# A change to a kernel

A Trainium2 kernel in raw Bass. Each change is traced through the code before it is run; then its result is given, and at the end why.

## The inputs

From the reference program:

~~~python
D_MODEL = 1024
BATCH = 1
SEQ = 256
DEPTH = 1
N_BRANCH = 4
BRANCH_W = D_MODEL // 2
DN_HEADS = 4
DN_DK = BRANCH_W // DN_HEADS
DN_DV = BRANCH_W // DN_HEADS
DN_CHUNK = 64
CONV_W = 4
GM_GROUPS = 4
GM_CH = BRANCH_W // GM_GROUPS
GM_CHUNK = 128
SW_HEADS = 8
SW_KV_HEADS = 2
SW_HD = BRANCH_W // SW_HEADS
SW_WINDOW = 128
SW_BLOCK = 128
MEM_LEN = 256
XM_HEADS = 4
XM_HD = BRANCH_W // XM_HEADS
EPS = 1e-6
NEG_INF = -1e30
IN_SPLITS = [
    3 * BRANCH_W,
    BRANCH_W,
    DN_HEADS,
    DN_HEADS,
    2 * BRANCH_W,
    BRANCH_W,
    SW_HEADS * SW_HD,
    SW_KV_HEADS * SW_HD,
    SW_KV_HEADS * SW_HD,
    BRANCH_W,
    XM_HEADS * XM_HD,
    BRANCH_W,
    N_BRANCH * D_MODEL,
]
D_IN = sum(IN_SPLITS)
DEPTH_2 = 2
N_MIXERS = 2
RMS_EPS = 1e-6
FFN_HIDDEN = 2816
Q_BLOCK = 128
NEG = -1e30
MLA_HEADS = 16
MLA_Q_LORA = 384
MLA_KV_LORA = 256
MLA_NOPE = 64
MLA_ROPE = 32
MLA_V = 64
ROPE_THETA = 10000.0
NSA_HEADS = 16
NSA_GROUPS = 4
NSA_QK = 64
NSA_V = 64
def setup_inputs(seed=0):
    out = dict(first_inputs(seed))
    for name, value in second_inputs(seed + 1).items():
        if name != "x":
            out[name + "_2"] = value
    return out
def setup_inputs(seed=0):
    import zlib
    import numpy as np
    out = dict(_drawn_inputs(seed))
    spreads = {}
    factors = {'norm_mem': 5.956,
     'sinks': 6.086,
     'ffn_norm_a_2': 8.0,
     'mix_norm_2': 8.0,
     'ffn_norm_b_2': 8.0,
     'final_norm_2': 32.648,
     'mla_q_norm_2': 8.0,
     'mla_kv_norm_2': 8.0,
     'nsa_cmp_pos_k_2': 22.44,
     'nsa_cmp_pos_v_2': 30.912,
     'rel_bias_2': 4.884}
    for name, (base, spread) in spreads.items():
        noise = np.random.default_rng([zlib.crc32(name.encode()), seed]).standard_normal(out[name].shape)
        drawn = base * np.exp(spread * noise) if base else spread * noise
        out[name] = __import__('jax').numpy.asarray(drawn.astype(out[name].dtype))
    for name, factor in factors.items():
        out[name] = (out[name] * factor).astype(out[name].dtype)
    return out
~~~

## The kernel

This version passes the check below. Parts that the changes do not touch are left out, as marked.

~~~python
import numpy as np
from contextlib import ExitStack
import concourse.bass as bass
from concourse import mybir
F32 = mybir.dt.float32
F32R = mybir.dt.float32r
ALU = mybir.AluOpType
ACT = mybir.ActivationFunctionType
AX = mybir.AxisListType
P = 128
S = 256
TT = S // P
D = 1024
KC = D // P
TW = 2048
CW = TW // KC
# ... lines 17 to 24 left out
SW_H, SW_KV, SW_D, SW_WIN = 8, 2, 64, 128
XM_H = 4
MLA_H, MLA_QL, MLA_KVL, MLA_N, MLA_R, MLA_V = 16, 384, 256, 64, 32, 64
# ... lines 28 to 32 left out
PAIRS = TT * DN_H
# ... lines 34 to 36 left out
def plan():
    t = ["mk0", "mk1", "mv0", "mv1"]
    t += ["xmq0", "xmq1", "xmz0", "xmz1"]
    t += ["swq0", "swq1", "swkv", "swz0", "swz1"]
    t += ["gmv0", "gmv1", "gmu0", "gmu1", "gmz0", "gmz1"]
# ... lines 42 to 63 left out
GATE_AND_UP = {f"f{f}{part}{i}" for f in range(4) for part in "gu" for i in range(FT)}
USED = {"ba": KC * P, "ng": KC * P, "uq0": 1536, "uq1": 1536, "uq2": 1536}
# ... lines 66 to 90 left out
def constants():
# ... lines 92 to 94 left out
    def put(name, a):
        con[:, CON[name]:CON[name] + a.shape[1]] = a
    put("ident", (i == j) * 1.0)
    put("upto", (j <= i) * 1.0)
    put("ones", np.ones((P, P)))
    dist = P + j - np.arange(2 * P)[None, :]
    put("causal", np.where(dist >= 0, 0.0, NEG))
    put("window", np.where((dist >= 0) & (dist < SW_WIN), 0.0, NEG))
    put("rowok", (j + P * np.arange(TT)[None, :] >= CMP_L - 1) * 1.0)
    half = MLA_R // 2
    inv = np.float32(10000.0) ** (-np.arange(half, dtype=np.float32) * np.float32(2.0) / MLA_R)
    ang = np.arange(S, dtype=np.float32)[None, :] * inv[:, None].astype(np.float32)
    put("cos", np.tile(np.cos(ang), (8, 1)))
    put("sin", np.tile(np.concatenate([np.sin(ang), -np.sin(ang)]), (4, 1)))
# ... lines 109 to 121 left out
    return con, level.reshape(P, LEVELS * P), hot
def lay_out(a):
    def cols(w, c0, n=CW):
        k = w.shape[0] // P
        return w[:, c0:c0 + n].reshape(k, P, n).transpose(1, 0, 2).reshape(P, k * n)
    def narrow(w, c0, n):
        return cols(np.concatenate([w[:, c0:c0 + n], np.zeros((D, P - n), np.float32)], axis=1), 0, P)
# ... lines 129 to 142 left out
    def put(name, t):
        stream[TILE[name], :, :t.shape[1]] = t
    for j in range(2):
        rows = slice(512 * j, 512 * j + 512)
        put(f"mk{j}", cols(mkv, CW * j))
        put(f"mv{j}", cols(mkv[rows], BW, 512))
        for name, o in (("xmq", o_xq), ("swq", o_sq), ("gmu", o_uv), ("gmz", o_gz)):
            put(f"{name}{j}", cols(w_in, o + CW * j))
        for name, o in (("xmz", o_xz), ("swz", o_sz), ("gmv", o_uv + BW), ("dnz", o_z)):
            put(f"{name}{j}", cols(w_in[rows], o, 512))
    put("swkv", cols(w_in, o_sk))
    put("ba", narrow(w_in, o_b, 2 * DN_H))
    for j in range(6):
        put(f"dn{j}", cols(w_in, o_qkv + CW * j))
    for n in range(NBR):
        for h in range(2):
            for g in range(2):
                put(f"gate{n}{h}{g}", cols(w_in[512 * g:512 * g + 512], o_g + D * n + 512 * h, 512))
            put(f"up{n}{h}", cols(a["w_up"][0, n], 512 * h, 512))
    for j in range(4):
        for name, w in (("out", a["w_out"]), ("mlao", a["mla_w_o_2"]), ("nsao", a["nsa_w_o_2"])):
            put(f"{name}{j}", cols(w[0][512 * (j % 2):512 * (j % 2) + 512], 512 * (j // 2), 512))
        put(f"nq{j}", cols(win_n, CW * j))
    for f in range(4):
        ab, l = "ab"[f % 2], f // 2
        g, u, d = (a[f"ffn_{ab}_w_{x}_2"][l] for x in ("gate", "up", "down"))
        for i in range(FT):
            put(f"f{f}g{i}", cols(g, CW * i))
            put(f"f{f}u{i}", cols(u, CW * i))
            put(f"f{f}d{i}", cols(d[CW * i:CW * (i + 1)], 0, D))
    put("mlain0", cols(win_m, 0))
    put("mlain1", cols(win_m, CW))
    rope = win_m[:, 640:672]
    last = np.concatenate([win_m[:, 512:640], np.zeros((D, 64), np.float32), rope, rope[:, 16:],
                           rope[:, :16]], axis=1)
# ... lines 178 to 184 stand in the diff
    put("uk", cols(np.ascontiguousarray(kv[:, :, 0]).reshape(MLA_KVL, D), 0, D))
    put("uv", cols(np.ascontiguousarray(kv[:, :, 1]).reshape(MLA_KVL, D), 0, D))
    for n, name in enumerate(("nkc", "nvc", "nks", "nvs", "nkw", "nvw")):
        put(name, cols(win_n, D + CW * n))
    put("ng", narrow(win_n, 2560, 3 * NSA_H))
    vec = np.zeros((P, NVEC), np.float32)
    for name, v in (("pre", a["norm_pre"][0]), ("mem", a["norm_mem"][0]), ("fa0", a["ffn_norm_a_2"][0]),
                    ("fa1", a["ffn_norm_a_2"][1]), ("mx0", a["mix_norm_2"][0]), ("mx1", a["mix_norm_2"][1]),
                    ("fb0", a["ffn_norm_b_2"][0]), ("fb1", a["ffn_norm_b_2"][1]),
                    ("qn", a["mla_q_norm_2"][0]), ("kvn", a["mla_kv_norm_2"][0]),
                    ("conv", a["conv_w"][0])):
        v = v.reshape(-1, P).T
        vec[:, VEC[name]:VEC[name] + v.shape[1]] = v
    row = np.zeros((P, NROW), np.float32)
    for name, v in (("onorm", a["dn_norm"][0]), ("gmn", a["gm_norm"][0]), ("bs", a["spatial_b"][0].reshape(-1)),
                    ("dtb", np.tile(a["dt_bias"][0], TT)), ("alog", np.tile(a["a_log"][0], TT)),
                    ("sink", a["sinks"][0])):
# ... lines 202 to 204 left out
    tok = lambda v: v[0].reshape(TT, P, D).transpose(1, 0, 2)
    blk = lambda w: w[0].reshape(CMP_L // 2, P, P).transpose(1, 0, 2).reshape(P, TW)
    pos = lambda p: p[0].reshape(CMP_L // 2, P).T
    tbl = np.full((BUCKETS + 1, NSA_H), NEG, np.float32)
    tbl[:BUCKETS] = a["rel_bias_2"]
    arrays = {
        "stream": stream, "x": tok(a["x"]), "mem": tok(a["mem"]), "row": row, "con": con,
# ... lines 212 to 220 left out
def build(nc, A, out):
    ctx = ExitStack()
    with ctx:
# ... lines 224 to 292 left out
        dn = carve(scr, [("cin", 3120), ("cact", 3072), ("tok", 3072), ("kb", 1024), ("rw", 512),
# ... lines 294 to 297 left out
        mlc = carve(late, [("rot", 512), ("kr", 512)], 1280)
        ml_turned = [r3(ml["y"][:, 1024 * n:1024 * n + 1024], 4) for n in range(2)]
# ... lines 300 to 339 left out
        def split_low_half(dve, t, half):
# ... lines 341 to 343 left out
            ins = nc.vector.tensor_tensor(low_of(t, c), raw[t % SLOTS][:, c], high_of(t, c).bitcast(F32),
# ... lines 345 to 351 left out
        class Chain:
            def __init__(self, eng, name):
                self.eng, self.sem, self.n = eng, s_(name), 0
            def mark(self, ins):
                ins.then_inc(self.sem, 1)
                self.n += 1
            def link(self, ins):
                self.mark(ins)
# ... lines 360 to 428 left out
        def updated(name, part=PARTS - 1):
            return PARTS * UPDATES.index(name) + part + 1
# ... lines 431 to 459 left out
        def pool_norm(pool, ch, name, tiles=range(TT)):
# ... lines 461 to 472 left out
        def pool_first_part(pool, ch, name, t, count):
            pool.wait_ge(squared, count)
            part = part_mean[name][:, 2 * t:2 * t + 1]
            ch.mark(nc.gpsimd.tensor_scalar(part, part, 1.0, EPS, ALU.mult, ALU.add))
# ... lines 477 to 515 left out
        def pe_late_turn(pe, name, t, chunks, part):
            pe.wait_ge(x_ready, updated(NORM_OF[name], part))
# ... lines 518 to 604 left out
        def pe_plain(pe, name, kind, after=None, acts=NT_):
# ... lines 606 to 620 left out
        HALVES = ["mv0", "gmv0", "out2", "mlao0", "mlao2", "nsao0", "nsao2"]
# ... lines 622 to 688 left out
        xm_v = [with_ones(xm["v"], t, XM_H, P) for t in range(TT)]
        sw_v_ = [with_ones(sw["v"], t, SW_KV, SW_D) for t in range(TT)]
        ml_v_ = [with_ones(v, 0, MLA_H, MLA_V) for v in (mls["v0"], ml["v1"])]
# ... lines 692 to 696 left out
        sw_qs, ns_qs = stacked(sw_queries, SW_H), stacked(ns_queries, NSA_H)
# ... lines 698 to 700 left out
        for h in range(XM_H):
            UNITS.append(dict(products=[(xm["q"][:, S * h:S * h + S], xm["k"][:, S * h:S * h + S])],
                              v=[v[:, h, :] for v in xm_v], d=P, causal=False, mask=None, scale=P ** -0.5))
        for h in range(SW_H):
            kv = h // (SW_H // SW_KV)
            UNITS.append(dict(products=[(sw_qs[:, h, :], k[:, kv, :]) for k in sw_ks],
                              v=[v[:, kv, :] for v in sw_v_], d=64, causal=True, mask=window, scale=SW_D ** -0.5))
        for h in range(MLA_H):
            UNITS.append(dict(products=[(r3(ml["q"], MLA_H)[:, h, :], r3(ml["k"], MLA_H)[:, h, :])],
# ... lines 710 to 717 left out
        XM0, SW0 = 0, XM_H
        MLA0 = SW0 + SW_H
        NSA0 = MLA0 + MLA_H
# ... lines 721 to 727 left out
        neg_sink = tiny(SW_H)
        def out_at(a):
            if a < SW0:
# ... lines 731 to 794 left out
        def pe_units(pe, first, n, lead, ready, fill=None, y=None):
# ... lines 796 to 814 left out
            def values(a):
                u = UNITS[a]
                pe.wait_ge(at_copied[a % 2], a // 2 + 1)
                if a >= SW0:
# ... lines 819 to 831 left out
            for a in range(first, first + n + 3):
                if a in (first + 2, first + 3):
                    lead(a - first - 2)
# ... lines 835 to 845 left out
                    values(a - 3)
                c, odd = divmod(a - (first + n - 2 * KC) - 7, 2)
                if y and odd == 0 and 0 <= c < KC - 2:
                    heads_here(pe, y, c)
                    pe_y(pe, y, c)
        def copy_probs(eng, a):
            w = cols_of(UNITS[a], 0).stop
            eng.wait_ge(at_turned, a + 1)
            if a >= 2:
                eng.wait_ge(at_out, a - 1)
            if a % 2 == 0:
                ins = nc.scalar.activation(at_p[0][:, 0:w], ps[2][:, 0:w], ACT.Copy)
# ... lines 858 to 864 stand in the diff
                if first <= a - 2 < first + n:
                    copy_probs(act, a - 2)
                if a < first + n:
                    u, b, r = UNITS[a], a % 3, a % RING
                    act.wait_ge(at_max, a + 1)
                    if a >= 3:
                        act.wait_ge(at_turned, a - 2)
                    if sinks:
                        if a >= first + RING:
                            act.wait_ge(at_read, 2 * ((a - RING) // 2) + 2)
                        at = TT * (a % 2)
                        nc.scalar.activation(at_sinkexp[a // 2 % 3][:, at:at + TT], at_nm[r], ACT.Exp,
                                             bias=row[:, ROW["sink"] + a - first:ROW["sink"] + a - first + 1])
                    src = at_s[b] if u["causal"] else ps[a % 2]
                    for t in (1, 0):
                        c = cols_of(u, t)
                        last = nc.scalar.activation(at_s[b][:, c], src[:, c], ACT.Exp,
# ... lines 882 to 887 stand in the diff
            for name in splits:
                act_step(act, name)
            if y:
                act_y(act, y, 3)
        def dve_scores(dve, ch, a, sinks):
            u, b, r = UNITS[a], a % 3, a % RING
            dve.wait_ge(at_scored, a + 1)
            if a >= 3:
                dve.wait_ge(at_turned, a - 2)
            if not u["causal"]:
                for t in (1, 0):
                    ch.mark(nc.vector.tensor_reduce(at_mx[r][:, t:t + 1], ps[a % 2][:, cols_of(u, t)], AX.X, ALU.max))
                return
            for t in (1, 0):
                c = cols_of(u, t)
                m = u["mask"] if t == 1 else u["mask"][:, P:2 * P]
                scale = q_negscale[:, t:t + 1] if u["scale"] is None else -u["scale"]
                most = neg_sink[:, a - SW0:a - SW0 + 1] if sinks else 3e38
                last = nc.vector.tensor_tensor_reduce(at_s[b][:, c], ps[a % 2][:, c], m, scale, most, ALU.add, ALU.min,
                                                      at_nm[r][:, t:t + 1])
            last.then_inc(at_max, 1)
        def dve_single_units(dve, ch, first, n, evac, lead, last_loads):
# ... lines 910 to 916 stand in the diff
                    dve.wait_ge(at_out, e + 1)
                    o, inv = out_at(e)[0], at_inv[e % 3]
                    ch.mark(nc.vector.reciprocal(inv[:, 0:TT], o[:, P:2 * (P + 1):P + 1]))
                if a < first + n:
                    dve_scores(dve, ch, a, False)
                ch.join()
                if a < first + n:
                    nc.vector.tensor_scalar(at_nm[a % RING], at_mx[a % RING], -UNITS[a]["scale"], None, ALU.mult)\
                        .then_inc(at_max, 1)
                if e >= first:
                    evac(e, o, inv).then_inc(at_read, 1)
        def dve_units(dve, ch, first, n, evac, lead, sinks=False, y=None, weigh=None, splits=()):
            for a in range(first, first + n + 5):
                if a in (first + 2, first + 3):
                    lead(a - first - 2)
                p, odd = divmod(a - 4, 2)
                ready = odd and first <= a - 4 < first + n
                if ready:
# ... lines 935 to 937 left out
                    if sinks:
                        ch.mark(nc.vector.tensor_tensor(by_unit(at_sums[p % 3]), sums, by_unit(at_sinkexp[p % 3]), ALU.add))
                    else:
                        ch.mark(nc.vector.reciprocal(by_unit(inv), sums))
                if a < first + n:
                    dve_scores(dve, ch, a, sinks)
                if ready and sinks:
                    ch.join()
                    ch.mark(nc.vector.reciprocal(inv, at_sums[p % 3]))
                elif ready and weigh:
                    ch.join()
                    ch.mark(weigh(p, inv))
# ... lines 950 to 955 left out
            for name in splits:
# ... lines 957 to 959 left out
        def bc(ap, n):
            return ap.unsqueeze(2).broadcast_to([ap.shape[0], ap.shape[1], n])
        def rep(ap, n):
            return ap.unsqueeze(1).broadcast_to([ap.shape[0], n, ap.shape[1]])
# ... lines 964 to 976 left out
        def act_step(act, name):
            if TILE[name] + 2 < NT:
                split_high(act, TILE[name] + 2)
# ... lines 980 to 989 left out
        d_beta, d_z, d_az, d_l, d_sp, d_ea, d_g, d_egc, d_dm, d_ekd = (tiny(PAIRS) for _ in range(10))
# ... lines 991 to 997 left out
        tok = dn["tok"].rearrange("p (t c d) -> p t c d", t=TT, c=12)
# ... lines 999 to 1010 left out
        (dn_conv, dn_act, dn_turn, dn_tok, dn_sum, dn_ready, dn_fm, dn_fa, dn_fd, dn_absz,
         dn_exps, dn_g, dn_gcs, dn_gcd, dn_egs, dn_diff, dn_ed, dn_kk, dn_la, dn_lm, dn_p, dn_pc, dn_y,
         dn_t, dn_u, dn_uc, dn_wc, dn_o0, dn_sc, dn_vnd, dn_osum, dn_out,
         dn_level, dn_tap0, dn_bas) = (
            s_("dn_" + n) for n in ("conv", "act", "turn", "tok", "sum", "ready", "fm", "fa", "fd",
# ... lines 1016 to 1021 left out
        kn_ = lambda t: [tok[:, t, 4 + h, :] for h in range(DN_H)]
        qn_ = lambda t: [tok[:, t, h, :] for h in range(DN_H)]
# ... lines 1024 to 1030 left out
        def xm_evac(a, o, inv):
            for t in range(TT):
                c = slice(P * (a - XM0), P * (a - XM0) + P)
# ... lines 1034 to 1064 left out
        def dve_low_keys(keys, n, src, part=slice(None)):
            for (own, to, k), (_, _, high_) in list(zip(key_parts(keys[1], n), key_parts(keys[0], n)))[part]:
# ... lines 1067 to 1366 left out
        first = [late[:, 2048:3072], dn["tok"][:, 0:1024]]
# ... lines 1368 to 1423 left out
        (ml_chigh, ml_sum, ml_ms, ml_rs, ml_diag, ml_spread, ml_rows, ml_kvm, ml_kvhigh, ml_kvlow, ml_kr,
         ml_krd, ml_qrd, ml_q, ml_qa, ml_qd, ml_ka, ml_kd, ml_va, ml_vd, ml_v) = (
            s_("ml_" + n) for n in ("chigh", "sum", "ms", "rs", "diag", "spread", "rows", "kvm", "kvhigh",
                                    "kvlow", "kr", "krd", "qrd", "q", "qa", "qd", "ka", "kd", "va", "vd", "v"))
# ... lines 1428 to 1440 left out
        MLA_SCALE = (MLA_N + MLA_R) ** -0.5
        mq, mk_ = r3(ml["q"], MLA_H), r3(ml["k"], MLA_H)
        mrot = r3(mlc["rot"], 2)
# ... lines 1444 to 1476 left out
        def _(sp):
            sp.dma_start(norm_src["mem"][:, 0, :], A["mem"][:, 0, :]).then_inc(mem_here[0], 16)
            sp.dma_start(norm_src["mem"][:, 1, :], A["mem"][:, 1, :]).then_inc(mem_here[1], 16)
            for b in range(4):
                c = slice(512 * b, 512 * b + 512)
                sp.dma_start(raw[0][:, c], A["stream"][0, :, c]).then_inc(raw_here[0] if b == 3 else first_here[b], 16)
            for b, here in enumerate((second_here, raw_here[1])):
                c = slice(1024 * b, 1024 * b + 1024)
                sp.dma_start(raw[1][:, c], A["stream"][1, :, c]).then_inc(here, 16)
            for t in range(2, SLOTS):
                sp.dma_start(raw[t][:], A["stream"][t]).then_inc(raw_here[t], 16)
            for t in range(SLOTS, 2 * SLOTS):
                sp.wait_ge(w_low, t - SLOTS + 1)
                sp.dma_start(raw[t % SLOTS][:], A["stream"][t]).then_inc(raw_here[t % SLOTS], 16)
                if t == SLOTS:
                    sp.dma_start(x[:, :, :], A["x"]).then_inc(x_here, 16)
                    sp.dma_start(con[:, CON["upto"]:NCON], A["con"][:, CON["upto"]:NCON]).then_inc(row_here, 16)
                    sp.dma_start(row[:], A["row"]).then_inc(row_here, 16)
            def sp_tiles(sp, first, end):
                with sp.Fori(first, end) as i:
                    for c in range(SLOTS):
                        tile = sp.snap(i * SLOTS + c)
                        sp.wait_ge(w_low, i * SLOTS + (c - SLOTS + 1))
                        sp.dma_start(raw[c][:], A["stream"][bass.ds(tile, 1)].rearrange("o p w -> (o p) w"))\
                            .then_inc(raw_here[c], 16)
# ... lines 1502 to 1521 stand in the diff
            for t in range(TT):
                sp.wait_ge(norm_scaled, TT * len(SCALED) + t + 1)
                sp.dma_start(out[:, t, 512:1024], finished(2 * t + 1)).then_inc(out_written, 16)
            sp.wait_ge(out_written, 16 * PARTS)
        @block.gpsimd
        def _(pool):
            ch = Chain(pool, "pool_chain")
            nc.gpsimd.memset(sw["k"], 0.0).then_inc(zeroed, 1)
            ch.mark(nc.gpsimd.memset(power, -0.5))
            ch.link(nc.gpsimd.memset(one_col, 1.0))
            for v in xm_v + sw_v_:
                last = nc.gpsimd.memset(v[:, :, v.shape[2] - 1:v.shape[2]], 1.0)
# ... lines 1534 to 1561 left out
            pool.wait_ge(ns_linec, 1)
            pool.dma_start(line, nt_["line"][0:NSA_H, :]).then_inc(ns_lined, 16)
            for v in ml_v_:
                last = nc.gpsimd.memset(v[:, :, MLA_V:MLA_V + 1], 1.0)
            last.then_inc(zeroed, 1)
            pool_both_norms(pool, ch, "mx0")
            root_here(pool, "mx0")
            for t in range(TT):
                nc.gpsimd.tensor_scalar(m_diag[:, t, :], ident, norm_rs["mx0"][:, t:t + 1], 1.0, ALU.mult, ALU.mult)\
                    .then_inc(ml_diag, 1)
            pool.wait_ge(ml_ms, 2)
            nc.gpsimd.tensor_tensor(m_rs, m_ms, power[:, 0:4], ALU.pow).then_inc(ml_rs, 1)
            pool.wait_ge(ml_rs, 1)
# ... lines 1575 to 1580 stand in the diff
            pool.dma_start(nl["w1"], A["w1"].rearrange("p m w -> p (m w)")).then_inc(ns_w1, 16)
            pool.dma_start(w2s[:, :, :], A["w2"]).then_inc(ns_w1, 16)
            pool.dma_start(poss[:, :, :], A["pos"]).then_inc(ns_w1, 16)
            nc.gpsimd.memset(n_kc, 0.0)
            for m in range(2):
                nc.gpsimd.memset(xx5[m][:, NSA_G, :], 0.0).then_inc(zeroed, 1)
            zeroed_here(pool, "xv")
            pool.wait_ge(ns_w1, 48)
            for m in range(2):
                nc.gpsimd.tensor_copy(xx5[m][:, NSA_G, 0:CMP_L:2], poss[:, m, :]).then_inc(ns_posed, 1)
            nc.gpsimd.memset(nl["vc"], 0.0).then_inc(zeroed, 1)
            pool_late_root(pool, ch, "f2")
            pool.wait_ge(ns_lined, 16)
# ... lines 1594 to 1614 left out
        def _(act):
# ... lines 1616 to 1648 left out
            for t in range(TT):
# ... lines 1650 to 1654 left out
                bank_read(f"mv{t}", nc.scalar.activation(xm_v[t][:, :, 0:P], r3(pair_bank("mv0", t)[:, :], XM_H), ACT.Copy,
                                                         scale=norm_rs["mem"][:, t:t + 1]))
            for j in range(2):
                name = f"xmq{j}"
                act_step(act, name)
                bank_read(name, nc.scalar.activation(xm["q"][:, 512 * j:512 * j + 512], read_bank(act, name)[:, :],
                                                     ACT.Copy))
            def act_z(name, z):
                act_step(act, f"{name}1")
                act.wait_ge(w_used, TILE[f"{name}1"] + 1)
                for t in range(TT):
                    bank_read(f"{name}{t}", nc.scalar.activation(as3(z, TT)[:, t, :], pair_bank(f"{name}0", t)[:, :],
                                                                 ACT.Silu))
            def act_swq(j):
                name = f"swq{j}"
# ... lines 1670 to 1681 stand in the diff
            act.wait_ge(w_used, TILE["swkv"] + 1)
            bank_read("swkv", nc.scalar.activation(sw_vt, ps[3][:, S:2 * S], ACT.Copy))
            act_step(act, "swz0")
            act_turn(act, "ym")
            act_high_keys(sw_ks, SW_KV, r3(ps[3][:, 0:S], 1)).then_inc(stack_high, 1)
            act.wait_ge(sw_turned, 1)
            for t in range(TT):
# ... lines 1689 to 1695 stand in the diff
                    half_here(act, "gmv0")
                else:
                    act.wait_ge(w_used, TILE["gmv1"] + 1)
                bank_read(f"gmv{t}", nc.scalar.activation(as3(gm["v"], TT)[:, t, :], pair_bank("gmv0", t)[:, :],
                                                          ACT.Gelu_apprx_tanh))
            act_turn(act, "yc")
            wait_bank(act, "gmv0")
            wait_bank(act, "gmv1")
            for t in range(TT):
                nc.scalar.activation(gm["sq"][:, 512 * t:512 * t + 512], gm["v"][:, 512 * t:512 * t + 512],
                                     ACT.Square, accum_out=gm_ss[:, t:t + 1]).then_inc(gm_sum, 1)
            for name, dst, func in (("gmu0", gm["u"][:, 0:512], ACT.Gelu_apprx_tanh),
# ... lines 1708 to 1717 left out
            for j in range(6):
                name = f"dn{j}"
                act_step(act, name)
                if j == 3:
                    act.wait_ge(dn_absz, 1)
                    nc.scalar.activation(r3(d_beta, TT), r3(d_ba, TT)[:, :, 0:DN_H], ACT.Sigmoid).then_inc(dn_exps, 1)
# ... lines 1724 to 1740 left out
            for c in range(2 * DN_H):
                last = nc.scalar.activation(dn["cin"][:, 1024 + P * c:1024 + P * c + P], tok[:, 1, c, :], ACT.Square,
# ... lines 1743 to 1805 left out
                .then_inc(ns_linec, 1)
            act_norm(act, "f0", (1,))
            act_ffn(act, 0, "mx0")
            for j in range(3):
                name = f"mlain{j}"
                act_step(act, name)
                bank = read_bank(act, name)
                for c in (2 * j, 2 * j + 1):
                    src = bank[:, S * (c % 2):S * (c % 2) + S]
                    if c < 3:
                        nc.scalar.activation(ch_[:, c, :], src, ACT.Copy, scale=vcol("qn", c))
                    elif c < 5:
                        nc.scalar.activation(m_kv[:, c - 3, :], src, ACT.Copy, scale=vcol("kvn", c - 3))
# ... lines 1819 to 1827 stand in the diff
                    nc.scalar.activation(ch_[:, 3:5, :], m_kvn, ACT.Copy).then_inc(ml_kvhigh, 1)
                act_step(act, f"uq{j}")
                for b in range(2):
                    uq_here(act, j, b)
                    h = 8 * (j - 1) + 4 * b
                    nc.scalar.activation(mq[0:64, h:h + 4:2, :], r3(ps[2 * (j % 2) + b][0:64, :], 2), ACT.Copy)\
                        .then_inc(ml_qa, 1)
                if j == 1:
                    act.wait_ge(ml_spread, 2)
                    nc.scalar.activation(m_rows[:, S:2 * S], ps[7][:, S:2 * S], ACT.Copy).then_inc(ml_rows, 1)
            act_step(act, "uk")
            for b in range(4):
                uk_here(act, b)
                nc.scalar.activation(mk_[0:64, 4 * b:4 * b + 4:2, :], r3(ps[4 + b][0:64, :], 2), ACT.Copy)\
# ... lines 1842 to 1844 left out
            def act_v(part):
                if part:
# ... lines 1847 to 1849 left out
            act_units(act, MLA0, MLA_H, act_v, y="mly", splits=("uv", "mlao0"))
# ... lines 1851 to 1894 left out
            def act_vw(part):
                if part:
                    act_token_values("nvw", ns_v["vw"])
            act_units(act, NSA0, 2 * NSA_H, act_vw, y="nsy", splits=("nvw", "nsao0"))
# ... lines 1899 to 1917 left out
        def _(dve):
# ... lines 1919 to 1945 left out
            ch.link(nc.vector.tensor_tensor(r3(xm["k"], 4), r3(xm["k"], 4), rep(root_row[:, :], 4), ALU.mult))
            dve.wait_ge(row_here, 32)
            ch.mark(nc.vector.tensor_scalar(neg_sink, rowof("sink", SW_H), -1.0, None, ALU.mult))
            for name in ("xmq0", "xmq1", "xmz0", "xmz1"):
                dve_step(dve, name)
            def dve_lead(part, name, z):
                if part == 0:
# ... lines 1953 to 1960 left out
            dve_single_units(dve, ch, XM0, XM_H, xm_evac, lambda part: dve_lead(part, "swq0", ("xmz0", "xmz1")),
# ... lines 1962 to 1971 left out
            def sw_evac(p, o, inv):
                yo, zo = (pair_of_heads(as3(b, TT), 2 * p - SW0, SW_D) for b in (sw["y"], sw["z"]))
                ch.link(nc.vector.tensor_tensor(yo, o, spread(inv, SW_D), ALU.mult))
                return nc.vector.tensor_tensor(yo, yo, zo, ALU.mult)
            dve_units(dve, ch, SW0, SW_H, sw_evac, lambda part: dve_lead(part, "gmv0", ("swz0", "swz1")), sinks=True)
# ... lines 1977 to 1997 left out
            for b in range(2):
                for t in range(TT):
                    src = ps[1 + b].rearrange("p (g t c) -> p g t c", g=2, t=TT)[:, :, t, :]
                    dst = gm["sq"].rearrange("p (g t c) -> p g t c", g=4, t=TT)[:, 2 * b:2 * b + 2, t, :]
                    ch.mark(nc.vector.tensor_tensor(dst, src, bs[:, 2 * b:2 * b + 2, :], ALU.add))
# ... lines 2003 to 2009 left out
            for j in range(6):
# ... lines 2011 to 2026 left out
                for tap in range(1, 4):
                    for c in (2 * j, 2 * j + 1):
                        w = vcol("conv", 12 * tap + c)
                        ins = nc.vector.scalar_tensor_tensor(out=cact[:, c, :], in0=cin[:, c, tap:tap + S],
# ... lines 2031 to 2034 left out
                        else:
                            ch.mark(ins)
                    if tap < 3:
                        ch.join()
            for j in range(6):
                dve.wait_ge(dn_turn, j + 1)
                nc.vector.tensor_copy(tok[:, :, 2 * j:2 * j + 2, :],
                                      ps[j % 4].rearrange("p (t c d) -> p t c d", t=TT, c=2)).then_inc(dn_tok, 1)
            nc.vector.tensor_copy(r3(d_Lm, PAIRS), bc(d_g, P)).then_inc(dn_g, 1)
            dve.wait_ge(dn_tok, 6)
            sqb = dn["cin"][:, 0:2048].rearrange("p (t c d) -> p t c d", t=TT, c=2 * DN_H)
            ch.link(nc.vector.tensor_tensor(sqb[:, 0], tok[:, 0, 0:8, :], tok[:, 0, 0:8, :], ALU.mult))
            nc.vector.tensor_reduce(d_ss[:, 0:8], sqb[:, 0], AX.X, ALU.add).then_inc(dn_sum, 1)
            dve_step(dve, FIRST[0][0])
            dve.wait_ge(dn_gcs, 1)
            ch.link(nc.vector.tensor_copy(d_gc, ps[0][:, 0:16]))
            nc.vector.tensor_tensor(d_dm, d_gc[:, 8:16], d_gc[:, 0:8], ALU.subtract).then_inc(dn_gcd, 1)
            for n in range(PAIRS):
                nc.vector.scalar_tensor_tensor(out=pair(d_E, n), in0=pair(ps[1 + n // 4], n % 4),
                                               scalar=d_gc[:, n:n + 1], in1=upto, op0=ALU.subtract, op1=ALU.mult)\
                    .then_inc(dn_diff, 1)
            dve_step(dve, FIRST[0][1])
            mixer_root_here(dve, "dn_in")
            rs = r3(d_rs, TT)
            ch.link(nc.vector.tensor_scalar(rs[:, :, 0:DN_H], rs[:, :, 0:DN_H], float(P) ** -0.5, None, ALU.mult))
# ... lines 2060 to 2068 stand in the diff
                ch.mark(nc.vector.tensor_tensor(kb[:, t], tok[:, t, 4:8, :], bc(d_beta[:, 4 * t:4 * t + 4], P),
                                                ALU.mult))
            ch.join()
            dve.wait_ge(dn_egs, 2)
            nc.vector.tensor_tensor(r3(dn["rw"], 4), kb[:, 1], bc(d_egc[:, 4:8], P), ALU.mult)
            nc.vector.tensor_tensor(r3(dn["kd"], 4), tok[:, 0, 4:8, :], bc(d_ekd[:, 0:4], P), ALU.mult)
            nc.vector.tensor_tensor(r3(d_qg, 4), tok[:, 1, 0:4, :], bc(d_egc[:, 4:8], P), ALU.mult)\
                .then_inc(dn_ready, 1)
            dve_first_up(dve, 0)
            for n, (_, dst, b) in enumerate(DN_TURNS):
                if n % 2:
                    dve.wait_ge(dn_fm, n + 1)
                    nc.vector.tensor_copy(dst, ps[b][:, :]).then_inc(dn_fd, 1)
            dve_step(dve, FIRST_UP[0])
            dve.wait_ge(dn_ed, 1)
            for b in range(2):
                dve.wait_ge(dn_kk, 2 + b)
                c = slice(512 * b, 512 * b + 512)
                ch.mark(nc.vector.tensor_tensor(d_L[:, c], ps[1 + b][:, :], d_E[:, c], ALU.mult))
            ch.join()
            dve.wait_ge(dn_level, 16)
            def mask_level(l):
                for b in range(2):
# ... lines 2092 to 2094 left out
                    nc.vector.tensor_tensor(r3(d_Lms[l % 2][:, c], 4), r3(d_L[:, c], 4),
                                            rep(d_level[:, l, :], 4), ALU.mult).then_inc(dn_lm, 1)
# ... lines 2097 to 2100 left out
                c = slice(512 * b, 512 * b + 512)
                nc.vector.tensor_tensor(d_A[:, c], ps[(3, FREE)[b]][:, :], d_E[:, c], ALU.mult).then_inc(dn_la, 1)
            dve.wait_ge(dn_lm, 2)
            ch.mark(nc.vector.tensor_tensor(r3(d_TT, PAIRS), rep(ident, PAIRS), r3(d_Lms[0], PAIRS), ALU.subtract))
            dve_step(dve, FIRST[1][0])
            dve.wait_ge(dn_la, 2)
            mask_level(1)
            ch.join()
            for b in range(2):
                dve.wait_ge(dn_p, b + 1)
                nc.vector.tensor_tensor(r3(d_T[:, 512 * b:512 * b + 512], 4), rep(ident, 4), r3(ps[b][:, :], 4),
                                        ALU.subtract).then_inc(dn_t, 1)
# ... lines 2113 to 2118 stand in the diff
                    if l < LEVELS - 1:
                        nc.vector.tensor_tensor(d_T[:, c], d_T[:, c], ps[2 + b][:, :], ALU.subtract)
                    nc.vector.tensor_tensor(d_TT[:, c], d_TT[:, c], ps[6 + b][:, :], ALU.subtract)\
                        .then_inc(dn_t, 1)
                if l == 2:
                    dve.wait_ge(dn_la, 2)
                    nc.vector.tensor_tensor(r3(d_A, PAIRS), r3(d_A, PAIRS), rep(upto, PAIRS), ALU.mult).then_inc(dn_la, 1)
                if l == 3:
                    dve_step(dve, FIRST[1][1])
                dve.wait_ge(dn_t, 2 * l + 2)
            dve_step(dve, "dnz0")
            dve.wait_ge(dn_u, 1)
# ... lines 2131 to 2137 left out
            ch.mark(nc.vector.tensor_copy(o[:, 0:512], ps[3][:, :]))
            dve.wait_ge(dn_o0, 4)
            ch.mark(nc.vector.tensor_copy(o[:, 512:1024], ps[0][:, :]))
# ... lines 2141 to 2146 left out
            ch.link(nc.vector.tensor_tensor(r3(o, PAIRS), r3(o, PAIRS), bc(d_or, P), ALU.mult))
            ch.link(nc.vector.tensor_tensor(r3(o, PAIRS), r3(o, PAIRS), rep(rowof("onorm", P), PAIRS), ALU.mult))
# ... lines 2149 to 2196 left out
            k_bank, kr = ps[bank_of("mlain2")][64:128, S:2 * S], mlc["kr"]
            ch.mark(nc.vector.tensor_tensor(mrot[64:128, 0, :], k_bank, cos_[64:128], ALU.mult))
# ... lines 2199 to 2201 left out
            ch.mark(nc.vector.tensor_tensor(kr[64:96, 0:S], mrot[64:96, 0, :], mrot[96:128, 1, :], ALU.subtract))
            ch.mark(nc.vector.tensor_tensor(kr[96:128, 0:S], mrot[96:128, 0, :], mrot[64:96, 1, :], ALU.add))
            dve_step(dve, "uq0")
# ... lines 2205 to 2207 left out
            for n, width in enumerate((MLA_QL, MLA_KVL)):
# ... lines 2209 to 2212 left out
            dve.wait_ge(ml_rows, 1)
            nc.vector.tensor_tensor(kr[64:128, S:2 * S], kr[64:128, 0:S], m_rows[64:128, 0:S],
                                    ALU.mult).then_inc(ml_kr, 1)
            for b in range(2):
                uq_here(dve, 0, b)
                for n, table in enumerate((cos_, sin_)):
                    last = nc.vector.tensor_tensor(ml_turned[n][:, 2 * b:2 * b + 2, :], r3(ps[b], 2), rep(table, 2),
                                                   ALU.mult)
                last.then_inc(ml_qd, 1)
            for j in (1, 2):
                if j == 2:
                    dve.wait_ge(ml_rows, 2)
                    nc.vector.tensor_tensor(m_kvn, m_kv, rep(m_rows[:, S:2 * S], 2), ALU.mult).then_inc(ml_kvm, 1)
# ... lines 2226 to 2231 left out
                for b in range(2):
                    uq_here(dve, j, b)
                    h = 8 * (j - 1) + 4 * b
                    nc.vector.tensor_copy(mq[0:64, h + 1:h + 4:2, :], r3(ps[2 * (j % 2) + b][64:128, :], 2))\
                        .then_inc(ml_qd, 1)
            for b in range(4):
                uk_here(dve, b)
                nc.vector.tensor_copy(mk_[0:64, 4 * b + 1:4 * b + 4:2, :], r3(ps[4 + b][64:128, :], 2))\
# ... lines 2240 to 2242 left out
            def dve_v(part):
                if part == 0:
# ... lines 2245 to 2248 left out
            dve_units(dve, ch, MLA0, MLA_H, ml_evac, dve_v, y="mly", splits=("uv",))
# ... lines 2250 to 2272 left out
            for m, name in enumerate(("nkc", "nvc")):
# ... lines 2274 to 2279 left out
                for g in range(2):
                    c = slice(64 * g, 64 * g + 64)
                    nc.vector.tensor_tensor(dst[0:64, g], src[c], root_two[c], ALU.mult)
                    ins = nc.vector.tensor_tensor(dst[64:128, g, :, 0:S - 1], src[c, :, 1:S], root_two[c, :, 1:S],
# ... lines 2284 to 2301 left out
            def low_keys(n, keys, part=slice(None)):
                dve.wait_ge(stack_high, STACKED + 4 + 2 + n + 1)
                ins = dve_low_keys(keys, NSA_G, r3(ns["new"], 2), part)
                if part.stop is None:
# ... lines 2306 to 2328 left out
            for t in range(TT):
# ... lines 2330 to 2336 left out
                nc.vector.tensor_tensor(st, st, bc(n_mx[:, c], k), ALU.subtract).then_inc(ns_cm, 1)
# ... lines 2338 to 2353 left out
            for t in range(TT):
                for half in range(2):
# ... lines 2356 to 2358 left out
                    nc.vector.tensor_tensor(
                        ny[:, t, 512 * half:512 * half + 512].rearrange("p (h d) -> p h d", h=8),
                        r3(ps[(2, 3, 6, 7)[n]], 8), bc(n_cg[:, NSA_H * t + h0:NSA_H * t + h0 + 8], 64), ALU.mult)\
# ... lines 2362 to 2374 left out
            dve_units(dve, ch, NSA0, 2 * NSA_H, nsa_evac, lambda part: low_keys(1, ns_ks["kw"], (slice(0, 2), slice(2, None))[part]), y="nsy", weigh=nsa_weigh, splits=("nvw",))
# ... lines 2376 to 2390 left out
        def _(pe):
# ... lines 2392 to 2447 left out
            def first_of_gmv(t):
                last = pe_pair(pe, "gmv0", 0, t)
                if t:
                    last.then_inc(w_used, 1)
            def rest_of_gmv(t):
                if t == 0:
                    pe_pair(pe, "gmv0", 1, 0).then_inc(half_done, 1)
                else:
                    pe_pair(pe, "gmv0", 1, 1, NT_, range(2))
            pe_units(pe, XM0, XM_H, lambda j: pe_half(pe, "swq0", "F", j), {},
                     lambda j: pe_half(pe, "swq1", "F", j))
            pe_swkv(pe)
            pe.wait_ge(at_read, XM0 + XM_H)
# ... lines 2461 to 2467 left out
            for name in ("swq0", "swq1"):
# ... lines 2469 to 2472 left out
            pe_units(pe, SW0, SW_H, first_of_gmv, {}, rest_of_gmv)
            pe_pair(pe, "gmv0", 1, 1, NT_, range(2, 4)).then_inc(w_used, 1)
            pe.wait_ge(at_read, SW0 + SW_H)
# ... lines 2476 to 2579 left out
            for n in range(PAIRS):
                last = nc.tensor.matmul(pair(ps[n // 4], n % 4), pair(d_TT, n), tok[:, n // 4, 8 + n % 4, :],
# ... lines 2582 to 2656 left out
            for j in range(3):
                t = TILE[f"uq{j}"]
                weights_here(pe, t)
                for b in range(2):
                    if j == 2:
                        pe.wait_ge(ml_qd, b + 1)
                    for c in range(2):
                        last = by_feature(ps[2 * (j % 2) + b][:, S * c:S * c + S], slot(t, 3, 512), P * (2 * b + c),
                                          C_, 3)
                    last.then_inc(w_used if b else ml_q, 1)
                    if j == 0 and b == 0:
                        pe.wait_ge(ml_chigh, 3)
                        for n, chunks in enumerate((range(3), range(3, 5))):
                            for tt in range(TT):
                                at = TT * n + tt
                                for c in chunks:
                                    last = nc.tensor.matmul(ps[6][:, at:at + 1], m_sq[:, c, P * tt:P * tt + P],
                                                            ones[:, 0:1], start=c == chunks[0], stop=c == chunks[-1])
# ... lines 2675 to 2680 stand in the diff
            wait_bank(pe, "mlain2")
            pe.wait_ge(ml_ms, 2)
            pe.wait_ge(ml_rows, 2)
            pe.wait_ge(ml_kvlow, 1)
            t = TILE["uk"]
            weights_here(pe, t)
            for c in range(8):
                last = by_feature(ps[4 + c // 2][:, S * (c % 2):S * (c % 2) + S], slot(t, 2, D), P * c, C_, 2, 3)
                if c % 2:
                    last.then_inc(w_used if c == 7 else ml_q, 1)
            t = TILE["uv"]
            weights_here(pe, t)
            pe.wait_ge(ml_qa, 4)
            pe.wait_ge(ml_qd, 6)
            def v_part(n, bank):
                return by_token(bank[:, :], slot(TILE["uv"], 2, D), 512 * (n % 2), 512, C_, 2, n // 2, 3)
            v_part(0, ps[2]).then_inc(ml_v, 1)
# ... lines 2698 to 2704 stand in the diff
                if part == 0:
                    v_part(2, ps[4]).then_inc(ml_v, 1)
                    pe.wait_ge(ml_va, 1)
                    pe.wait_ge(ml_vd, 1)
                else:
                    v_part(3, ps[5]).then_inc(w_used, 1)
            pe_units(pe, MLA0, MLA_H, rest_of_v, {MLA0: lambda: pe.wait_ge(ml_va, 2),
                                                 MLA0 + MLA_H // 2: lambda: pe.wait_ge(ml_vd, 2)}, y="mly")
            pe_y_out(pe, "mly")
            pe_y_out_rest(pe, "mly", "f1")
            pe_ffn(pe, 1, "f2")
            pe_ffn(pe, 2, "mx1")
            pe_first_feature(pe, "nkc", "mx1")
# ... lines 2718 to 2790 left out
            def window_values(part):
                pe_half(pe, "nvw", "T", part)
                if part:
# ... lines 2794 to 2801 left out
def kernel(**inputs):
# ... lines 2803 to 2811 left out
    return np.ascontiguousarray(np.asarray(y).transpose(1, 0, 2)).reshape(1, S, D)
~~~

## The check

Each version is built for the chip and then run in the instruction-level simulator with its race detector on. The run must end, and the outputs must be finite and agree with the reference within bounds. A version can fail by a data race, a semaphore race, a deadlock, NaN or inf, wrong values, a read of memory that it has not written, or a refusal by the build. The simulator fills memory that was never written with NaN and refuses most reads of bytes that still belong to an earlier tile.

## Change 1, to the kernel above

~~~diff
--- before.py
+++ after.py
@@ -178,7 +178,7 @@
     put("mlain2", cols(last, 0))
     q = wuq.reshape(MLA_QL, MLA_H, MLA_N + MLA_R)
     nope, rope = (np.ascontiguousarray(v).reshape(MLA_QL, -1) for v in (q[:, :, :MLA_N], q[:, :, MLA_N:]))
-    put("uq0", cols(rope, 0, 512))
+    put("uq0", cols(rope.reshape(MLA_QL, 4, 4, MLA_R).transpose(0, 2, 1, 3).reshape(MLA_QL, 512), 0, 512))
     for j in range(2):
         put(f"uq{j + 1}", cols(nope, 512 * j, 512))
     kv = wukv.reshape(MLA_KVL, MLA_H, 2, 64)
@@ -858,7 +858,7 @@
             else:
                 ins = nc.scalar.activation(at_p[1][:, 0:w], ps[3][:, 0:w], ACT.Copy)
             ins.then_inc(at_copied[a % 2], 1)
-        def act_units(act, first, n, lead, sinks=False, y=None, splits=()):
+        def act_units(act, first, n, lead, sinks=False, y=None, splits=(), behind={}):
             for a in range(first, first + n + 3):
                 if a in (first + 2, first + 3):
                     lead(a - first - 2)
@@ -882,6 +882,8 @@
                                                     scale=-1.0 if u["causal"] else u["scale"],
                                                     bias=at_nm[r][:, t:t + 1])
                     last.then_inc(at_exp, 1)
+                if a - first in behind:
+                    behind[a - first]()
                 b, off = divmod(a - (first + n - 2 * KC) - 10, 4)
                 if y and off == 0 and b >= 0:
                     act_y(act, y, b)
@@ -910,7 +912,7 @@
             for a in range(first, first + n + 4):
                 if a in (first + 2, first + 3):
                     lead(a - first - 2)
-                if a == first + n:
+                if a == first + n + 1:
                     last_loads()
                 e = a - 4
                 if e >= first:
@@ -1502,20 +1504,18 @@
             def sp_tile(sp, t):
                 sp.wait_ge(w_low, t - SLOTS + 1)
                 sp.dma_start(raw[t % SLOTS][:], A["stream"][t]).then_inc(raw_here[t % SLOTS], 16)
-            def sp_latent_rows(sp):
-                sp.wait_ge(ml_kr, 1)
-                sp.dma_start(mk_[64:128, :, :], rep(mlc["kr"][64:128, S:2 * S], MLA_H)).then_inc(ml_krd, 16)
+            def sp_turned_queries(sp):
                 sp.wait_ge(ml_qd, 2)
                 for j in range(4):
                     for n in range(2):
-                        sp.dma_start(mq[64 + 32 * n:96 + 32 * n, j::4, :], ml_turned[n][32 * j:32 * j + 32])\
+                        sp.dma_start(mq[64 + 32 * n:96 + 32 * n, 4 * j:4 * j + 4, :], ml_turned[n][32 * j:32 * j + 32])\
                             .then_inc(ml_qrd, 16)
             latent = TILE["uv"] // SLOTS
             sp_tiles(sp, 2, latent)
             for t in range(SLOTS * latent, SLOTS * latent + SLOTS):
                 sp_tile(sp, t)
                 if t == TILE["uv"]:
-                    sp_latent_rows(sp)
+                    sp_turned_queries(sp)
             sp_tiles(sp, latent + 1, NT // SLOTS)
             for t in range(NT // SLOTS * SLOTS, NT):
                 sp_tile(sp, t)
@@ -1575,6 +1575,10 @@
             for t in range(TT):
                 nc.gpsimd.tensor_scalar(m_diag[:, TT + t, :], ident, m_rs[:, TT + t:TT + t + 1], 1.0, ALU.mult, ALU.mult)\
                     .then_inc(ml_diag, 1)
+            pool.wait_ge(ml_diag, 4)
+            pool.wait_ge(ml_kr, 1)
+            nc.gpsimd.tensor_copy(mk_[64:128, :, :], rep(mlc["kr"][64:128, S:2 * S], MLA_H)).then_inc(ml_krd, 1)
+            pool.wait_ge(ml_krd, 1)
             pool_late_root(pool, ch, "f1")
             pool.wait_ge(x_ready, updated("mla"))
             pool.wait_ge(ns_lined, 16)
@@ -1670,12 +1674,8 @@
                 act_high_queries(sw_qs, j, read_bank(act, name)[:, :]).then_inc(stack_high, 1)
             act_step(act, "xmz0")
             act_z("xmz", xm["z"])
-            def act_first_swq(part):
-                if part == 0:
-                    act_step(act, "swq0")
-                else:
-                    act_swq(0)
-            act_units(act, XM0, XM_H, act_first_swq)
+            act_units(act, XM0, XM_H, lambda part: None if part else act_step(act, "swq0"),
+                      behind={XM_H - 1: lambda: act_swq(0)})
             act_step(act, "swq1")
             act_swq(1)
             act_step(act, "swkv")
@@ -1689,7 +1689,8 @@
                 last = nc.scalar.activation(sw_v_[t][:, :, 0:SW_D], r3(ps[2][:, P * t:P * t + P], SW_KV), ACT.Copy)
             last.then_inc(stack_high, 1)
             act_z("swz", sw["z"])
-            act_units(act, SW0, SW_H, lambda part: None if part else act_step(act, "gmv0"), sinks=True)
+            act_step(act, "gmv0")
+            act_units(act, SW0, SW_H, lambda part: None, sinks=True)
             act_step(act, "gmv1")
             for t in range(TT):
                 if t == 0:
@@ -1819,9 +1820,9 @@
                     if c < 5:
                         last = nc.scalar.activation(m_sq[:, c, :], src, ACT.Square)
                 last.then_inc(ml_chigh, 1)
+            act_step(act, "uq0")
             act.wait_ge(ml_spread, 1)
             nc.scalar.activation(m_rows[64:128, 0:S], ps[7][64:128, 0:S], ACT.Copy).then_inc(ml_rows, 1)
-            act_step(act, "uq0")
             for j in (1, 2):
                 if j == 2:
                     act.wait_ge(ml_kvm, 1)
@@ -2060,9 +2061,6 @@
             for t in range(TT):
                 ch.mark(nc.vector.tensor_tensor(tok[:, t, 0:8, :], tok[:, t, 0:8, :], bc(d_rs[:, 8 * t:8 * t + 8], P),
                                                 ALU.mult))
-            for t in range(TT):
-                ch.mark(nc.vector.tensor_tensor(tok[:, t, 8:12, :], tok[:, t, 8:12, :],
-                                                bc(d_beta[:, 4 * t:4 * t + 4], P), ALU.mult))
             ch.join()
             kb = heads(dn["kb"])
             for t in range(TT):
@@ -2113,6 +2111,10 @@
             for l in range(1, LEVELS):
                 if l + 1 < LEVELS:
                     mask_level(l + 1)
+                if l == 2:
+                    for t in range(TT):
+                        ch.mark(nc.vector.tensor_tensor(tok[:, t, 8:12, :], tok[:, t, 8:12, :],
+                                                        bc(d_beta[:, 4 * t:4 * t + 4], P), ALU.mult))
                 for b in range(2):
                     c = slice(512 * b, 512 * b + 512)
                     dve.wait_ge(dn_y, 2 * (l - 1) + b + 1)
@@ -2675,6 +2677,8 @@
                         last.then_inc(ml_sum, 1)
                     if j == b and j < 2:
                         pe.wait_ge(ml_diag, TT * j + TT)
+                        if j:
+                            pe.wait_ge(ml_rows, 1)
                         for n in range(TT * j, TT * j + TT):
                             last = nc.tensor.matmul(pair(ps[7], n), ones, m_diag[:, n, :], start=True, stop=True)
                         last.then_inc(ml_spread, 1)
@@ -2698,7 +2702,7 @@
             v_part(1, ps[3]).then_inc(ml_v, 1)
             pe.wait_ge(ml_ka, 4)
             pe.wait_ge(ml_kd, 4)
-            pe.wait_ge(ml_krd, 16)
+            pe.wait_ge(ml_krd, 1)
             pe.wait_ge(ml_qrd, 16 * 8)
             zeroed_here(pe, "mla_ones")
             def rest_of_v(part):
~~~

### Trace

1. Hunks in order.
 - `lay_out`: columns of `uq0` permuted.
 - `act_units`: new `behind` hook, called after the exponentials of unit `a`.
 - `dve_single_units`: `last_loads()` moves from `a == first + n` to `first + n + 1`.
 - SP: the key-row DMA into `mk_[64:128]` is dropped, and the query DMAs take `4 * j:4 * j + 4` instead of `j::4`.
 - Pool: a `tensor_copy` into `mk_[64:128]`, with `ml_krd` +1.
 - ACT: `act_swq(0)` goes behind unit 3, `act_step("gmv0")` goes before the SW units, and `act_step("uq0")` goes before the `ml_spread` wait.
 - DVE: the beta product on `tok[:, t, 8:12]` moves into level 2.
 - PE: new `ml_rows` wait at j=1, and the `ml_krd` wait drops from 16 to 1.

2. Permutation. `rope` has column 32h+d. With h = 4a+b, the reshape to (4,4,32) and `transpose(0, 2, 1, 3)` puts that column at 128b+32a+d. PE chunk 2b'+c reads columns from `P * (2 * b + c)`, so chunk b holds, at partitions 32a to 32a+31, head 4a+b. `ml_turned[n]` has the chunk as its middle index. The DMA for j takes partitions 32j to 32j+31 and chunks 0..3, which are heads 4j..4j+3, and writes `mq[..., 4 * j:4 * j + 4, :]`. For j=2, chunk 1 gives head 9, destination index 9. Both sides are [32,4,256]. Do the tables depend on the head? `cos` repeats every 16 rows and `sin` every 32, so any 32-row head block sees the same table. The values agree.

3. Query DMA ordering. The SP function loses `wait_ge(ml_kr, 1)`. It keeps `wait_ge(ml_qd, 2)`, and DVE issues both `ml_qd` increments after the `ml_kr` instruction. The DMAs read only `ml_turned`, which those increments cover. There are still 8 DMAs against `16 * 8`.

4. Pool copy, operands. `rep(mlc["kr"][64:128, S:2 * S], MLA_H)` is [64,16,256], and `mk_[64:128, :, :]` is [64,16,256]. Both are SBUF; the Trainium skill bars GpSimd from PSUM only. Who writes the source? DVE writes `kr[64:128, S:2 * S]` with `.then_inc(ml_kr, 1)`, and Pool waits for `ml_kr` 1. The skill's GPSIMD page warns that one Pool instruction does not order the cores of the next; here the source comes from DVE and the wait is explicit, and `pool.wait_ge(ml_krd, 1)` follows.

5. Pool copy, destination. DVE and ACT write `mk_[0:64]`, other partitions. PE waits `ml_krd` 1 before the units. The only increment shown on that semaphore is now Pool's +1, so 1 means complete. Could old data in `ml["k"]` still be in use, since the copy no longer sits behind tile `uv`? `ml_kr` follows `ml_rows` 1, which follows `ml_spread` 1, which PE issues after the `m_sq` matmuls and after all of `mlain`; everything older than the MLA projections is behind that chain. Whether something of the MLA stage shares those bytes is in left-out carve lines.

6. Cycle through Pool? Pool waits `ml_diag` 4 (its own), then `ml_kr`. The chain is: `ml_kr` needs ACT's `ml_rows` 1, which needs `ml_spread` 1, which needs `ml_diag` 2, issued by Pool before its `ml_ms` wait. `ml_ms` comes from DVE after `ml_sum`, which PE gives at j=0, b=0. The printed `n, width` loop stands ahead of `dve.wait_ge(ml_rows, 1)`. No step needs a later Pool instruction; `pool_late_root("f1")` serves a stage after MLA.

7. ACT order at `uq0`. `act_step("uq0")` splits tile `uq0`+2 = `uq2` before the copy of `ps[7][64:128, 0:S]`. PE at j=1, b=1 now waits `ml_rows` 1 before writing columns S.. of the same bank. Does the split need PE past that point? It could at most need a tile already used; the printed PE loop finishes `uq0` at j=0, b=1 without any `ml_rows` wait. If it needed `uq1` used there would be a cycle, but prefetch by two means at least the slots of `uq0`, `uq1` and the new tile coexist, or `uq0` is freed. So no cycle. The new PE wait keeps PE's second spread off bank 7 until ACT's read completes. Second copy: ACT waits `ml_spread` 2, `ml_rows` becomes 2. Good.

8. XM units. n=4, first=0. ACT a=2: `act_step("swq0")`. a=3: lead does nothing, `copy_probs(1)`, exponentials of unit 3, then `behind[3]` runs `act_swq(0)`. It needs PE's `swq0` second half, issued at PE's iteration 3 lead, which depends on earlier units only. a=4..6 then copy units 2 and 3. Does anything before that point need `act_swq(0)`? DVE scores 0..3 and PE's units print no such wait; DVE's `last_loads`, possibly a consumer, is later still, at a=5. The range runs to a=7, so it is executed once, and `ch.join()` of a=5 follows. At a=4 DVE now does evacuation 0, waiting `at_out` 1, without `last_loads`. Could PE's output 0 need it? The body of that lambda is left out; the weights of `swq1` that `fill` uses are split two tiles ahead, at `xmz1`.

9. SW units. `act_step("gmv0")` now splits `gmu0` (tile 15) before any SW exponential. Two conditions can block it.
 - Raw data: SP waits `w_low` 15-SLOTS+1; `range(2, SLOTS)` with two slots loaded earlier suggests SLOTS at least 3, giving at most 13, that is tiles through `swz1`, split low by the `swkv` step ahead of the units.
 - Weight slot: with three slots, tile 12 (`swz1`) must be used, and `act_z("swz")` has just waited `w_used` for `swz1`. With two slots it would need `gmv0` used, which PE does at iteration SW0+3, possibly after needing exponential 0; that would hang. The split's wait is left out. The explicit `act.wait_ge(w_used, TILE[f"{name}1"] + 1)` right after `act_step(act, f"{name}1")` would be redundant if the step waited for its own tile, which points to three slots or more.

10. Beta product. Shapes are unchanged: [128,4,128] by `bc` of four columns. Readers of `tok` 8:12: the ACT squares take c<8, `kb`, `kd` and `d_qg` take 0:8, and PE's `u` matmuls take `8 + n % 4` with the final `d_TT`. The reused `dn["tok"][:, 0:1024]` is t=0, c<8, clear of v at 1024:1536. Is the write complete before PE reads? The products sit in front of the l=2 updates, whose `dn_t` increments come later on DVE, and `dve.wait_ge(dn_t, 2 * l + 2)` follows each level. The skill's PSUM page calls the VectorE queue strict FIFO; the printed `ml_qd` increment relies likewise on a later DVE instruction for an earlier write. l=2 is reached, since l=3 is tested in the same loop. `ch.mark` raises its own count, so later joins remain consistent. v is scaled once per t, before the last level ends.

11. Weighing. No printed fault stands. The riskiest new access is Pool's write of `mk_[64:128]`, closed by `pool.wait_ge(ml_kr, 1)` and PE's `wait_ge(ml_krd, 1)`. Residual doubt lies in the early `act_step("gmv0")`, whose slot wait is unseen, which would show as a hang, and in hidden aliasing of `ml["k"]`, which would show as a race. The forecast is a pass.

Verdict before the run: it passes the check (chance of passing: 83 in 100).

### Result

The version passed the check. It also gave the right result on a Trainium2 chip.

## Why change 1 passed

A near version failed with a data race:

~~~text
RaceCondition: Serialization hazard (Pool instruction with Q7 core 4 reading SBUF partitions 64-79 then Pool instruction with Q7 core 0 reading SBUF partitions 64-79): the earlier instruction is Pool instruction #55 and engine Pool is only synchronized with Pool instructions through #53 when the current instruction issues; two Q7 cores both reading, or both writing, the same 16 SBUF partitions at the same time can corrupt data and hang the Pool engine (seen on trn2 hardware). Make the Pool engine wait for the earlier instruction's completion before it issues the current one.
Earlier instruction:
[cut]
~~~

From that version to this one:

~~~diff
--- before.py
+++ after.py
@@ -1576,6 +1576,8 @@
                 nc.gpsimd.tensor_scalar(m_diag[:, TT + t, :], ident, m_rs[:, TT + t:TT + t + 1], 1.0, ALU.mult, ALU.mult)\
                     .then_inc(ml_diag, 1)
+            pool.wait_ge(ml_diag, 4)
             pool.wait_ge(ml_kr, 1)
             nc.gpsimd.tensor_copy(mk_[64:128, :, :], rep(mlc["kr"][64:128, S:2 * S], MLA_H)).then_inc(ml_krd, 1)
+            pool.wait_ge(ml_krd, 1)
             pool_late_root(pool, ch, "f1")
             pool.wait_ge(x_ready, updated("mla"))
@@ -2676,4 +2678,6 @@
                     if j == b and j < 2:
                         pe.wait_ge(ml_diag, TT * j + TT)
+                        if j:
+                            pe.wait_ge(ml_rows, 1)
                         for n in range(TT * j, TT * j + TT):
                             last = nc.tensor.matmul(pair(ps[7], n), ones, m_diag[:, n, :], start=True, stop=True)
~~~

The risk lies in Pool's own neighbours. The new `tensor_copy` into `mk_[64:128, :, :]` starts at partition 64, so its core 0 serves partitions 64-79. The `tensor_scalar` calls on `m_diag` before it read `ident`, and core 4 serves partitions 64-79 there if they start at partition 0, as the message's core 4 indicates.

The rule comes from the message: two Q7 cores must not both read, or both write, the same 16 partitions at once. The GPSIMD page says why program order does not prevent it: a core starts the next Pool instruction as soon as its own share is done.

The near version lacked `pool.wait_ge(ml_diag, 4)`. Its run stopped because Pool was synchronized only through #53, so nothing had made it wait for #55. #55 is likely the last `m_diag` product, and #53 likely the `ALU.pow` covered by `pool.wait_ge(ml_rs, 1)`. `ml_kr` did not help: its chain needs only the first two `ml_diag` increments. Four cover all four products.

PE's `ml_rows` wait keeps its second write to `ps[7]` behind ACT's moved read. The near run stopped before showing this (not run).

The trace in hindsight. The forecast was right, but the deciding hazard was not found. Step 4 quotes the warning about Pool cores, then answers it only for the DVE-written source; cores 4 and 0 reading partitions 64-79 are never compared. Step 6 treats `ml_diag` 4 only as a link in a possible cycle. Step 7 does give the purpose of PE's `ml_rows` wait. Step 7 is false in "If it needed `uq1` used there would be a cycle": PE's `w_used` increment for `uq1` sits on the last matmul of j=1, b=1, which the code issues before the new `ml_rows` wait.

Step 8 is false in "a=4..6 then copy units 2 and 3": `first <= a - 2 < first + n` admits only a=4 and a=5.

Steps 5, 7, 8 and 9 rested partly on left-out lines (aliasing of `ml["k"]`, the split's waits, `last_loads`), and step 10 inferred completion from queue order. The pass settles the hang and race doubts for the checker.

To carry over. When a Pool instruction is added whose operands start at another partition than its Pool neighbours', compare which core serves each group of 16 partitions, and look for a completion wait both before and after it, for shared reads as well as for data dependencies.
